# A change to a kernel

A Trainium2 kernel in raw Bass. Each change is traced through the code before it is run; then its result is given, and at the end why.

## The inputs

From the reference program:

~~~python
D_MODEL = 1024
BATCH = 1
SEQ = 256
DEPTH = 2
D_FF = 2816
RET_HEADS = 4
RET_QK_DIM = 128
RET_V_DIM = 128
RET_CHUNK = 128
MLA_HEADS = 8
MLA_NOPE = 64
MLA_ROPE = 32
MLA_V = 64
Q_LORA = 256
KV_LORA = 128
Q_BLOCK = 128
ROPE_THETA = 10000.0
EPS = 1e-6
RET_Q_W = RET_HEADS * RET_QK_DIM
RET_V_W = RET_HEADS * RET_V_DIM
IN_SPLITS = [RET_Q_W, RET_Q_W, RET_V_W, RET_V_W, Q_LORA, KV_LORA, MLA_ROPE]
IN_WIDTH = sum(IN_SPLITS)
IN_OFFSETS = list(np.cumsum(IN_SPLITS)[:-1])
MIX_WIDTH = RET_HEADS * RET_V_DIM + MLA_HEADS * MLA_V
DEPTH_2 = 1
GRID_W = 64
ATTN_HEADS = 8
ATTN_KV_HEADS = 2
GQA_GROUP = ATTN_HEADS // ATTN_KV_HEADS
HEAD_DIM = 64
ROPE_AXIS_DIM = HEAD_DIM // 2
HGRN_HEADS = 4
HGRN_DK = 128
HGRN_DV = 128
HGRN_CHUNK = 32
HGRN_SCALE = HGRN_DK ** -0.5
N_GROUPS = 4
EXPERTS_PER_GROUP = 8
N_EXPERTS = N_GROUPS * EXPERTS_PER_GROUP
TOP_K = 2
D_EXPERT = 512
ATTN_Q_W = ATTN_HEADS * HEAD_DIM
ATTN_KV_W = ATTN_KV_HEADS * HEAD_DIM
HGRN_K_W = HGRN_HEADS * HGRN_DK
def setup_inputs(seed=0):
    out = dict(first_inputs(seed))
    for name, value in second_inputs(seed + 1).items():
        if name != "x":
            out[name + "_2"] = value
    return out
def setup_inputs(seed=0):
    import zlib
    import numpy as np
    out = dict(_drawn_inputs(seed))
    spreads = {}
    factors = {'ret_head_norm': 3.318,
     'q_lat_norm': 7.483,
     'kv_lat_norm': 6.282,
     'qn_nope': 5.081,
     'qn_rope': 8.0,
     'kn_nope': 8.0,
     'kn_rope': 8.0,
     'g_mix_2': 3.902,
     'q_norm_2': 8.0,
     'k_norm_2': 8.0,
     'hgrn_norm_2': 18.97,
     'lb_fwd_2': 3.49,
     'lb_bwd_2': 3.903,
     'b_router_group_2': 30.456,
     'b_router_expert_2': 64.0,
     'g_ffn_2': 8.0,
     'w_router_group_2': 3.465,
     'w_router_expert_2': 3.402,
     'w_exp_gate_2': 3.228,
     'w_exp_up_2': 3.019,
     'w_exp_down_2': 3.013}
    for name, (base, spread) in spreads.items():
        noise = np.random.default_rng([zlib.crc32(name.encode()), seed]).standard_normal(out[name].shape)
        drawn = base * np.exp(spread * noise) if base else spread * noise
        out[name] = __import__('jax').numpy.asarray(drawn.astype(out[name].dtype))
    for name, factor in factors.items():
        out[name] = (out[name] * factor).astype(out[name].dtype)
    return out
~~~

## The kernel

This version passes the check below. Parts that the changes do not touch are left out, as marked.

~~~python
import math
from contextlib import ExitStack
import numpy as np
import concourse.bass as bass
from concourse import mybir
ACT = mybir.ActivationFunctionType
ALU = mybir.AluOpType
F32 = mybir.dt.float32
F32R = mybir.dt.float32r
I32 = mybir.dt.int32
AX = mybir.AxisListType.X
P = 128
D = 1024
S = 256
T = S // P
KC = D // P
# ... lines 17 to 26 left out
MH, NOPE, ROPE = 8, 64, 32
# ... lines 28 to 31 left out
AH, AKV, AD = 8, 2, 64
GH, GD, GC = 4, 128, 32
# ... lines 34 to 37 left out
NG, EG, NE, FE = 4, 8, 32, 512
BS = 32
Q = P // BS
MAXB = 2 * S // BS + NE
FK = FE // P
LOGITS = NG + NE
# ... lines 44 to 46 left out
def constants():
# ... lines 48 to 59 left out
    same = np.arange(P)[:, None] // GC == np.arange(P)[None, :] // GC
# ... lines 61 to 68 left out
    before = np.triu(np.ones((P, P)), 1)
    square = np.concatenate([before, np.ones((P, P))], axis=1).astype(np.float32)
    return {"route": np.ascontiguousarray(route), "square": square, "axial": np.ascontiguousarray(axial.astype(np.float32)), "reach": reach, "carry": np.ascontiguousarray(carry),
            "ident": np.eye(P, dtype=np.float32), "decay": decay.astype(np.float32),
# ... lines 73 to 75 left out
def program(nc, a, out, stages):
    with ExitStack() as ctx:
# ... lines 78 to 83 left out
        def at(name, shape, kb, dt=F32):
            return nc.alloc_sbuf_tensor_at(name, shape, dt, offset=base + int(kb * KB))
# ... lines 86 to 88 left out
        x = at("x", [P, T, D], 96)
        xn = at("xn", [P, T, D], 104)
        hboth = at("hboth", [P, KC, 2, S], 112, F32R)
        hhi, hlo = hboth[:, :, 0, :], hboth[:, :, 1, :]
        gain = at("gain", [P, D], 108)
# ... lines 94 to 96 left out
        gcols = at("gcols", [P, len(NORMS), KC], 207)
# ... lines 98 to 168 left out
        ident = at("ident", [P, P], 192)
# ... lines 170 to 184 left out
        expert_gu = [at(f"expert_gu{e}", [P, KC, Q, 2 * P], kb) for e, kb in enumerate((0, 48, 144))]
        expert_dn = [at(f"expert_dn{e}", [P, FK, D], kb + 32) for e, kb in enumerate((0, 48, 144))]
        kept_gu = [at(f"kept_gu{n}", [P, w, Q, 2 * P], kb) for n, (w, kb) in enumerate([(2, 128), (2, 136), (2, 96), (2, 112)])]
        hcol = at("hcol", [P, KC, S], 112)
        sink = at("sink", [P, D], 194.75)
        logits = at("logits", [P, T, LOGITS], 120)
        pick = at("pick", [P, T, 2, NE], 120.5)
        both = at("both", [P, T, NE], 122)
        place = at("place", [P, T, 2, NE], 122.25)
        e8 = at("e8", [P, T, NE], 122.75)
        g4 = at("g4", [P, T, 6, NG], 123)
        x8 = at("x8", [P, T, 6, EG], 123.25)
        blocks = at("blocks", [P, 3, NE], 123.75)
        fcum = at("fcum", [P, NE + 1], 125)
        cum = at("cum", [P, NE + 1], 124.25, I32)
        one = at("one", [P, T, 12], 124.5)
        diag = at("diag", [P, 8, P], 194.75)
        y_sb = at("y_sb", [P, D // Q], 206)
        h_e = at("h_e", [P, KC, BS], 121)
        e_th = at("e_th", [P, FE // Q], 202.25)
        e_sg = at("e_sg", [P, FE // Q], 202.75)
        e_hid = at("e_hid", [P, FE // Q], 126)
# ... lines 207 to 212 stand in the diff
        route = at("route", [P, 2 * NE + 2 * (MAXB + 1) + S // BS - 1], 192.5)
        square = at("square", [P, 2 * P], 193.5)
        rows4 = at("rows4", [P, 4, S], 194.75)
        give = at("give", [P, S], 198.75)
        give2 = at("give2", [P, S], 127)
        rel = at("rel", [P, 2 * T, MAXB + 1], 201.4375)
        pos_i = at("pos_i", [P, T], 205, I32)
        ang = at("ang", [P, T, NF], 142)
        turns = at("turns", [P, T, NF], 143)
        freq = at("freq", [P, NF], 144)
        sums = at("sums", [P, 2, MH, T], 205.25)
        bank = [ctx.enter_context(nc.psum_tensor(f"bank{i}", [P, 512], F32)) for i in range(8)]
        Y = bank[0:4]
        G_, U_ = bank[4:8:2], bank[5:8:2]
        TR = [bank[6], bank[7], bank[4], bank[5]]
        raw_landed = [[sem(f"raw_landed{p}{j}") for j in range(3)] for p in range(2)]
        hi_ready = sem("hi_ready")
        lo_ready = sem("lo_ready")
        split_used = sem("split_used")
        x_loaded = sem("x_loaded")
        consts_loaded = sem("consts_loaded")
# ... lines 234 to 257 left out
        x_ready = sem("x_ready")
        squares_ready = sem("squares_ready")
        xn_ready = sem("xn_ready")
# ... lines 261 to 343 left out
        logits_done = sem("logits_done")
        logits_copied = sem("logits_copied")
        expin_ready = sem("expin_ready")
        expout_ready = sem("expout_ready")
# ... lines 348 to 361 left out
        gathered = sem("gathered")
        he_ready = sem("he_ready")
# ... lines 364 to 392 left out
        def turned(i):
            return KC * i
# ... lines 395 to 471 left out
        def _(sp):
            sp.dma_start(ident[:], a["ident"]).then_inc(x_loaded, 16)
# ... lines 474 to 479 left out
            def ffn_batch(i, par, cols, wait):
                _, l, n = plan[i][0]
                wg, wu, wd = (a[f"ffn{n}_w_{w}"] for w in ("gate", "up", "down"))
                for j in range(3):
# ... lines 484 to 488 left out
                    else:
                        src = wd[l, bass.ds(cols * 2 * P, 2 * P), :].rearrange("(h p) n -> p h n", p=P)
                        dst = raw[:, par, j, :].rearrange("p (h n) -> p h n", n=D)
# ... lines 492 to 520 left out
            def gate_up(e, j, used):
                src = a["exp_gu"][bass.ds(e, 1), :, :].rearrange("e p n -> p (e n)")
                dst = expert_gu[j][:].rearrange("p k q n -> p (k q n)")
                n = KC * Q * P
# ... lines 525 to 532 left out
            if moe:
# ... lines 534 to 546 left out
                def kept_part(n, done):
                    c = slice(n * 4 * Q * P, (n + 1) * 4 * Q * P)
                    sp.dma_start(kept_gu[n][:].rearrange("p k q n -> p (k q n)"), a["exp_gu"][KEPT, :, c]).then_inc(done, 16)
                def gate_up_part(e, j, k0, k1, done):
                    c = slice(k0 * 2 * Q * P, k1 * 2 * Q * P)
# ... lines 552 to 583 left out
                sp.wait_ge(logits_done, 2)
                kept_part(3, kept_rest_landed)
                sp.wait_ge(squares_ready, 2 * (last + 1) + 2)
                sp.wait_ge(xn_ready, T)
                sp.wait_ge(logits_done, 4)
# ... lines 589 to 599 left out
            for t in range(T):
                for h in range(2):
                    if not moe:
                        sp.wait_ge(x_ready, 4 * len(stages) - 2 * (T - 1 - t))
                    elif h == 0:
                        sp.wait_ge(x_ready, 4 * len(plan) + t + 1)
                    else:
                        sp.wait_ge(xn_ready, 2 * T + t + 1)
                    sp.dma_start(out[0, t * P:(t + 1) * P, h * 512:(h + 1) * 512],
                                 (xn if moe else x)[:, t, h * 512:(h + 1) * 512]).then_inc(stored, 16)
            sp.wait_ge(stored, 32 * T)
        @block.gpsimd
        def _(gp):
# ... lines 613 to 624 left out
            for i, (st, b, m) in enumerate(plan):
                if st[0] == "mix2":
                    gp.wait_ge(x_ready, 4 * (i - 1))
# ... lines 628 to 646 left out
                if st[0] == "mid":
                    if last_mid is not None:
                        gp.wait_ge(x_ready, 4 * last_mid + 4)
# ... lines 650 to 689 left out
            if moe:
                gp.wait_ge(msc_ready, MH * kinds("mid") + 8)
                for dst, src in [
                    (w_router[:], a["router"]),
# ... lines 694 to 699 left out
                gp.dma_start(gain[:], a["g_ffn_2"][0:1, :].broadcast_to([P, D])).then_inc(tables_loaded, 16)
                rsqrt(T, nr[:, 0, :])
        @block.scalar
        def _(act):
            def split_hi(st, par, value, job, half, m, slot, inc=1):
# ... lines 705 to 708 left out
                nc.scalar.activation(slot_view(whi, slot, src), src, ACT.Copy).then_inc(hi_ready, inc)
            def norm_columns(i):
                if i == 0:
                    act.wait_ge(rest_loaded, 32)
                for k in range(KC):
# ... lines 714 to 716 left out
            def norm_square(i, t):
                act.wait_ge(x_ready, 4 * i + 2 * t - 2) if i else act.wait_ge(rest_loaded if t else x_loaded, 32)
                nc.scalar.activation(xn[:, t, :], x[:, t, :], ACT.Square,
                                     accum_out=small[:, 0, t:t + 1]).then_inc(squares_ready, 1)
            def row_scale(i):
                act.wait_ge(rcol_made, rcol_index(i) + 1)
                nc.scalar.activation(rcol[:], bank[7 if plan[i][0][0] == "mix2" else 0][:, 0:S], ACT.Copy).then_inc(rcol_ready, 1)
# ... lines 724 to 727 left out
            def ffn(i):
# ... lines 729 to 733 left out
                def window(c, o, r, last=False):
                    k = o // 2
                    act.wait_ge(split_used, OPEN + m - 4 + 3 * c)
                    nc.scalar.activation(gate_b[:, o % 2, :], G_[o % 2][:, S:2 * S], ACT.Copy).then_inc(lows_copied, 1)
# ... lines 738 to 740 left out
                    nc.scalar.activation(up_b[:, o % 2, :], U_[o % 2][:, S:2 * S], ACT.Copy).then_inc(lows_copied, 1)
                    act.wait_ge(actf_ready, base + c + 1)
                    nc.scalar.activation(act_hi[:, o % 2, :], act_f[:, o % 2, :], ACT.Copy).then_inc(acthi_ready, 1)
# ... lines 744 to 768 left out
            def mixer(i):
# ... lines 770 to 774 left out
                def turned_heads(o, t):
                    if o:
                        act.wait_ge(gkq_ready, 2 * z + 2)
                    for hh in range(2):
# ... lines 779 to 783 left out
                        else:
                            ins = nc.scalar.activation(dst, src, ACT.Copy)
                        ins.then_inc(mT_ready, 1)
                def turned_rows(o):
                    for t in range(T):
                        act.wait_ge(rtr_ready, 4 * z + 2 * o + t + 1)
                        nc.scalar.activation(qkT[o][:, :, t * P:(t + 1) * P],
                                             bank[(0, 1)[o] + 2 * t][:].rearrange("p (h c) -> p h c", c=P),
                                             ACT.Copy).then_inc(qkT_ready, 1)
# ... lines 793 to 801 left out
                def turned_weights(j):
                    for g in range(2):
                        act.wait_ge(ptr_ready, 8 * z + 2 * j + g + 1)
                        nc.scalar.activation(probT[j % 2][:, g, :], bank[(4, 6)[j % 2] + g][:, 0:3 * P], ACT.Copy).then_inc(pT_ready, 1)
                def high(j):
                    act.wait_ge(pv_ready, 4 * z + j + 1)
                    nc.scalar.activation(ymhi[:, j, :], bank[(4, 6)[j % 2]][:, 0:S], ACT.Copy).then_inc(ymhi_ready, 1)
# ... lines 809 to 816 left out
                for t in range(T):
                    act.wait_ge(lattr_ready, 2 * z + t + 1)
                    nc.scalar.activation(lat_hi[:, :, t * P:(t + 1) * P],
                                         bank[4 + t][:, 0:LAT].rearrange("p (k c) -> p k c", c=P),
                                         ACT.Copy).then_inc(lathi_ready, 1)
                splits(13)
                product(5)
                for t in range(T):
                    for h in range(2):
                        nc.scalar.activation(q[:, t, h * LAT:(h + 1) * LAT], bank[1 - t + 2 * h][:, 0:LAT], ACT.Copy).then_inc(q_ready, 1)
# ... lines 827 to 837 left out
                for t in range(T):
                    for h in range(2):
                        nc.scalar.activation(vm[:, t, h * S:(h + 1) * S].rearrange("p (h d) -> p h d", d=NOPE),
                                             bank[4 + 2 * t + h][:].rearrange("p (h d) -> p h d", d=P)[:, :, NOPE:P],
                                             ACT.Copy).then_inc(vm_ready, 1)
# ... lines 843 to 880 left out
                for t in range(T):
                    act.wait_ge(yrt_ready, 2 * z + t + 1)
                    nc.scalar.activation(hhi[:, 0:4, t * P:(t + 1) * P], bank[5 + 2 * t][:].rearrange("p (k c) -> p k c", c=P),
                                         ACT.Copy).then_inc(yrhi_ready, 1)
                splits(35)
            def mixer2(i):
# ... lines 887 to 916 left out
                def state_rows(d):
                    for t in range(T):
                        act.wait_ge(kst_ready, 2 * d + t + 1)
                        nc.scalar.activation(g_ksr[:, t, :], bank[2 + t][:], ACT.Copy).then_inc(ksr_ready, 1)
# ... lines 921 to 934 left out
                def turned_weights(j):
                    act.wait_ge(ptr_ready, 8 * kinds("mid") + 2 * j + 1)
                    nc.scalar.activation(a_pT[j][:, 0, :], bank[2 + 2 * (j % 2)][:], ACT.Copy).then_inc(apTa_ready, 1)
                def high(g, k0, k1, cols, src):
                    act.wait_ge(yt_ready, g + 1)
                    nc.scalar.activation(hhi[:, k0:k1, cols], src[:].rearrange("p (k c) -> p k c", k=k1 - k0), ACT.Copy).then_inc(yhi_ready, 1)
# ... lines 941 to 994 left out
                for g in range(3):
                    act.wait_ge(atr_ready, g + 1)
                    if g == 0:
                        nc.scalar.activation(aT_k[:], bank[2][:, 0:S], ACT.Copy).then_inc(aT_ready, 1)
                        nc.scalar.activation(aT_q[:, 0, :], bank[2][:, S:2 * S], ACT.Copy).then_inc(aT_ready, 1)
                    else:
                        nj = 2 if g == 1 else 1
                        nc.scalar.activation(aT_q[:, 2 * g - 1:2 * g - 1 + nj, :],
                                             bank[2 + g][:, 0:nj * S].rearrange("p (j c) -> p j c", c=S),
                                             ACT.Copy).then_inc(aT_ready, 1)
# ... lines 1005 to 1022 left out
                weights(3)
                splits(46)
                turned_weights(2)
                splits(47)
                turned_weights(3)
                splits(48)
                for g in range(2):
                    high(2 + g, 2 * g, 2 * g + 2, slice(0, S), bank[2 + g])
                splits(50)
                for c in range(2):
                    for t in range(T):
                        high(4 + 2 * c + t, 4 - 4 * c, 8 - 4 * c, slice(t * P, (t + 1) * P), bank[4 + 2 * c + t])
                    splits((53, 59)[c])
            def experts(i):
                n = turned(i)
                for t in range(T):
                    act.wait_ge(x_ready, 4 * i + 2 * t - 2)
                    if t:
                        act.wait_ge(squares_ready, 2 * i + 1)
                    nc.scalar.activation(sink[:], x[:, t, :], ACT.Square, accum_out=small[:, 0, t:t + 1]).then_inc(squares_ready, 1)
                    for h in range(2 if t == 0 else 1):
# ... lines 1044 to 1051 stand in the diff
                    nc.scalar.activation(xn[:, t, :], xn[:, t, :], ACT.Identity, scale=nr[:, 0, t:t + 1]).then_inc(xn_ready, 1)
                act.wait_ge(expin_ready, 1)
                nc.scalar.activation(g4[:, :, 1, :], g4[:, :, 0, :], ACT.Exp).then_inc(expout_ready, 1)
                act.wait_ge(expin_ready, 2)
                nc.scalar.activation(x8[:, :, 1, 0:1], x8[:, :, 0, 0:1], ACT.Exp).then_inc(expout_ready, 1)
                act.wait_ge(picks_ready, 2)
                for v_ in range(2):
                    for t in range(T):
                        ins = nc.scalar.activation(diag[:, 2 * (2 + v_) + t, :], ident[:], ACT.Identity, scale=one[:, t, 10 + v_:11 + v_])
                ins.then_inc(expout_ready, 1)
                for o in range(2):
                    act.wait_ge(rows_done, o + 1)
                    nc.scalar.activation(rows4[:, 2 - 2 * o:4 - 2 * o, :].rearrange("p v c -> p (v c)"), bank[7][:],
                                         ACT.Copy).then_inc(rows_ready, 1)
                act.wait_ge(cum_ready, 1)
                total = act.value_load(cum[0:1, NE:NE + 1], min_val=NE, max_val=MAXB)
                with act.Fori(0, total) as k:
                    act.wait_ge(gu_done, k + 1)
                    nc.scalar.activation(e_th[:], bank[4][:, 0:P], ACT.Tanh, scale=0.5).then_inc(eth_ready, 1)
                    act.wait_ge(ydown_done, k + 1)
                    nc.scalar.activation(y_sb[:], bank[5][:, 0:D // Q], ACT.Copy).then_inc(y_copied, 1)
                for t in range(T):
                    act.wait_ge(y_ready, ends_of(i) + 2 * t + 2)
                    nc.scalar.activation(xn[:, t, 512:1024], Y[2 * t + 1][:], ACT.Copy).then_inc(xn_ready, 1)
# ... lines 1076 to 1096 left out
        def _(dve):
# ... lines 1098 to 1134 left out
            def norm_columns(i):
                if i == 0:
                    dve.wait_ge(rest_loaded, 32)
                for k in range(KC):
# ... lines 1139 to 1142 left out
            def norm_mean(i):
                dve.wait_ge(squares_ready, 2 * i + 2)
                root([mean_eps(0, T, D)])
# ... lines 1146 to 1162 left out
            def update_row(i, scale, t):
                for h in range(2):
                    result(i, t, h)
                    by = nr[:, scale, t:t + 1] if isinstance(scale, int) else scale
                    nc.vector.scalar_tensor_tensor(x[:, t, h * 512:(h + 1) * 512], Y[2 * t + h][:], by,
                                                   x[:, t, h * 512:(h + 1) * 512],
                                                   ALU.mult, ALU.add).then_inc(x_ready, 1)
# ... lines 1170 to 1398 left out
            def mixer2(i):
# ... lines 1400 to 1634 left out
                nc.vector.tensor_tensor(w_router[:], w_router[:], gcols[:, i + 1, :].rearrange("p (k o) -> p k o", o=1).broadcast_to([P, KC, LOGITS]),
# ... lines 1636 to 1638 left out
                for t in range(T):
                    update_row(i, 0.5, t)
                    if t == 0:
                        dve.wait_ge(x_ready, 4 * i + 2)
                        nc.vector.tensor_tensor(xn[:, 0, :], x[:, 0, :], gain[:], ALU.mult).then_inc(xn_ready, 1)
            def experts(i):
                low = route[:, 0:NE]
                c = NE
                first_slot = route[:, c:c + MAXB + 1]
                c += MAXB + 1
                slot_of = route[:, c:c + MAXB + 1]
                c += MAXB + 1
                c += S // BS - 1
                ROUNDER = 1.5 * 2.0 ** 23
                iota = route[:, c:c + NE]
                V = nc.vector
                def value(j, t=slice(0, T)):
                    return one[:, t, j:j + 1]
                def first_of(hit, tmp, width, o):
                    ids = low[:, 0:width].rearrange("p (o w) -> p o w", o=1).broadcast_to([P, T, width])
                    link(V.tensor_tensor(tmp, hit, ids, ALU.mult))
                    link(V.tensor_reduce(value(o), tmp, AX, ALU.min))
                    link(V.tensor_tensor(hit, ids, value(o).broadcast_to([P, T, width]), ALU.is_equal))
                n = turned(i)
                dve.wait_ge(tr_ready, n + 4)
# ... lines 1664 to 1673 stand in the diff
                                              ALU.mult, ALU.add) for t in range(T)])
                V.memset(blocks[:, 2, :], ROUNDER)
                V.memset(fcum[:, 0:1], 0.0)
                V.memset(cum[:, 0:1].bitcast(F32), 0.0)
                def groups(w):
                    return w.rearrange("p t (g e) -> p t g e", g=NG)
                gl = logits[:, :, 0:NG]
                ge, gh, gt = (g4[:, :, o, :] for o in (1, 2, 3))
                link(V.tensor_reduce(value(0), gl, AX, ALU.max))
                V.tensor_tensor(g4[:, :, 0, :], gl, value(0).broadcast_to([P, T, NG]), ALU.subtract).then_inc(expin_ready, 1)
                link(V.tensor_tensor(gh, gl, value(0).broadcast_to([P, T, NG]), ALU.is_equal))
                first_of(gh, gt, NG, 3)
                in_group = gh.rearrange("p t (g o) -> p t g o", o=1).broadcast_to([P, T, NG, EG])
                link(V.tensor_tensor(groups(e8[:]), groups(logits[:, :, NG:]), in_group, ALU.mult))
                xs, h1, h2, tm = (x8[:, :, o, :] for o in (5, 2, 3, 4))
                link(V.tensor_reduce(xs, e8[:].rearrange("p t (g e) -> p t e g", g=NG), AX, ALU.add))
                link(V.tensor_reduce(value(4), xs, AX, ALU.max))
                link(V.tensor_tensor(h1, xs, value(4).broadcast_to([P, T, EG]), ALU.is_equal))
                first_of(h1, tm, EG, 6)
                link(V.scalar_tensor_tensor(tm, h1, -1e30, xs, ALU.mult, ALU.add))
                link(V.tensor_reduce(value(7), tm, AX, ALU.max))
                V.tensor_tensor(x8[:, :, 0, 0:1], value(7), value(4), ALU.subtract).then_inc(expin_ready, 1)
                link(V.tensor_tensor(h2, tm, value(7).broadcast_to([P, T, EG]), ALU.is_equal))
                first_of(h2, tm, EG, 8)
                link(*[V.tensor_tensor(groups(pick[:, :, e, :]), in_group,
# ... lines 1699 to 1707 stand in the diff
                V.tensor_scalar(value(10), value(9), 0.5, None, ALU.mult)
                V.scalar_tensor_tensor(value(11), second, 0.5, value(9), ALU.mult, ALU.mult).then_inc(picks_ready, 1)
                dve.wait_ge(counts_done, 1)
                before_me = bank[5][:, 0:T * NE].rearrange("p (t n) -> p t n", t=T)
                V.tensor_tensor(hits[:, 0:T, :], iota.rearrange("p (o s) -> p o s", o=1).broadcast_to([P, T, BS]),
                                before_me[:, :, 0:1].broadcast_to([P, T, BS]), ALU.is_equal).then_inc(take_step, 1)
                dve.wait_ge(take_step, 1)
                V.tensor_tensor(take[:], hits[:, 0:T, :], both[:, :, 0:1].broadcast_to([P, T, BS]), ALU.mult).then_inc(take_ready, 1)
                dve.wait_ge(counts_done, 2)
                link(V.tensor_scalar(blocks[:, 0, :], bank[7][:, 0:NE], 1.0, (BS - 1) / 2, ALU.max, ALU.add))
# ... lines 1718 to 1723 stand in the diff
                link(V.tensor_tensor(place[:], pick[:], e8[:].rearrange("p t (o n) -> p t o n", o=1).broadcast_to([P, T, 2, NE]), ALU.mult))
                link(V.tensor_reduce(one[:, :, 2:4], place[:], AX, ALU.add))
                link(V.tensor_tensor(rel[:].rearrange("p (t e) m -> p t e m", e=2),
                                     one[:, :, 2:4].rearrange("p t (e o) -> p t e o", o=1).broadcast_to([P, T, 2, MAXB + 1]),
                                     first_slot.rearrange("p (a o m) -> p a o m", a=1, o=1).broadcast_to([P, T, 2, MAXB + 1]), ALU.subtract))
                def tokens_to_slots(kk, value_):
                    V.tensor_tensor(hits[:], iota.rearrange("p (o s) -> p o s", o=1).broadcast_to([P, 2 * T, BS]),
                                    rel[:, :, kk].broadcast_to([P, 2 * T, BS]), ALU.is_equal).then_inc(take_step, 1)
# ... lines 1732 to 1741 stand in the diff
                ins.then_inc(diag_ready, 1)
                dve.wait_ge(rows_ready, 2)
                total = dve.value_load(cum[0:1, NE:NE + 1], min_val=NE, max_val=MAXB)
                with dve.Fori(0, total) as k:
                    tokens_to_slots(bass.ds(k + 1, 1), k + 2)
                    dve.wait_ge(eth_ready, k + 1)
                    V.scalar_tensor_tensor(e_sg[:], e_th[:], 1.0, bank[4][:, 0:P], ALU.add, ALU.mult).then_inc(block_step, 1)
                    dve.wait_ge(block_step, k * 3 + 1)
                    V.tensor_tensor(e_hid[:], e_sg[:], bank[4][:, P:2 * P], ALU.mult).then_inc(block_step, 1)
                    dve.wait_ge(block_step, k * 3 + 2)
                    V.transpose(e_hidT[:].rearrange("p k s -> p (k s)"), e_hid[:]).then_inc(ehid_ready, 1)
                    slots_to_columns(k + 2)
                    dve.wait_ge(given, k + 1)
                    V.scalar_tensor_tensor(give[:], rows4[:, 0, :], slot_of[:, bass.ds(k, 1)], rows4[:, 2, :], ALU.is_equal, ALU.mult)
                    V.scalar_tensor_tensor(give2[:], rows4[:, 1, :], slot_of[:, bass.ds(k, 1)], rows4[:, 3, :],
                                           ALU.is_equal, ALU.mult).then_inc(block_step, 1)
                    dve.wait_ge(block_step, k * 3 + 3)
                    V.tensor_tensor(give[:], give[:], give2[:], ALU.add).then_inc(give_ready, 1)
                for t in range(T):
                    dve.wait_ge(y_ready, ends_of(i) + 2 * t + 1)
                    V.tensor_copy(xn[:, t, 0:512], Y[2 * t][:]).then_inc(x_ready, 1)
# ... lines 1763 to 1799 left out
        def _(pe):
# ... lines 1801 to 1807 left out
            def norm_columns(i):
                for g in range(2):
                    for t in range(T):
                        if i:
                            pe.wait_ge(x_ready, 4 * (i - 1) + 2 * t + g + 1)
                        elif t:
                            pe.wait_ge(rest_loaded, 32)
                        for k in range(4 * g, 4 * g + 4):
                            ins = nc.tensor.transpose(turned_bank(i, k)[:, (k % 2) * S + t * P:(k % 2) * S + (t + 1) * P],
                                                      x[:, t, k * P:(k + 1) * P], ident[:])
                            if t == T - 1:
                                ins.then_inc(tr_ready, 1)
            def row_scale(i):
                pe.wait_ge(rb_ready, T * rcol_index(i) + T)
                for t in range(T):
                    ins = nc.tensor.matmul(bank[7 if plan[i][0][0] == "mix2" else 0][:, t * P:(t + 1) * P], rb[:, t, :], ident[:],
                                           start=True, stop=True)
                ins.then_inc(rcol_made, 1)
            def ffn(i):
# ... lines 1827 to 1832 left out
                def low_products(out_, wl, mm, used):
                    pe.wait_ge(lo_ready, mm + 1)
                    for k in range(KC):
                        ins = nc.tensor.matmul(out_[:, 0:S], wl[:, k, :], hhi[:, k, :], start=False, stop=k == KC - 1,
                                               skip_group_check=True)
                    ins.then_inc(split_used, used)
                def gate_up(o, mg, mu, sg_, su_, scale=False):
                    for e, (mm, slot) in enumerate([(mg, sg_), (mu, su_)]):
# ... lines 1841 to 1845 left out
                        for k in range(KC):
                            high_product(out_, wh, k)
                        low_products(out_, wl, mm, 1)
                def first_gate_up(mg, mu):
                    gate, up = ((G_[0], *parts(mg), mg, 1), (U_[0], *parts(mu), mu, 2))
                    for both in ([(gate,), (up,)] if i == 0 else [(gate, up)]):
                        for _, _, _, mm, _ in both:
                            pe.wait_ge(hi_ready, mm + 1)
                        for k in range(KC):
# ... lines 1855 to 1885 left out
            def mixer(i):
# ... lines 1887 to 1908 left out
                def turn_rows(o):
                    for t in range(T):
                        for h in range(RH):
                            ins = nc.tensor.transpose(bank[(0, 1)[o] + 2 * t][:, h * P:(h + 1) * P], rows[:, o, t, h * P:(h + 1) * P], ident[:])
                        ins.then_inc(rtr_ready, 1)
                def turn_heads(o, t):
                    for hh in range(2):
                        for h in range(4):
                            ins = nc.tensor.transpose(bank[(4, 6)[t] + hh][0:QD, h * P:(h + 1) * P],
                                                      (q, kf)[o][:, t, (4 * hh + h) * QD:(4 * hh + h + 1) * QD], ident[:])
# ... lines 1919 to 1931 left out
                def turn_weights(j):
                    for g in range(2):
                        pe.wait_ge(share_ready, 8 * z + 2 * j + g + 1)
                        for o in range(3):
                            ins = nc.tensor.transpose(bank[(4, 6)[j % 2] + g][:, o * P:(o + 1) * P],
                                                      prob[j % 2][:, g, o * P:(o + 1) * P], ident[:])
                        ins.then_inc(ptr_ready, 1)
                def weigh(j):
                    pe.wait_ge(pT_ready, 8 * z + 2 * j + 2)
                    o = bank[(4, 6)[j % 2]]
                    for g in range(2):
                        p_, c = slice(NOPE * g, NOPE * (g + 1)), slice((2 * j + g) * NOPE, (2 * j + g + 1) * NOPE)
                        nc.tensor.matmul(o[p_, 0:S], vm[:, 0, c], probT[j % 2][:, g, 0:S], start=True, stop=False,
                                         tile_position=(0, NOPE * g), skip_group_check=True)
                        ins = nc.tensor.matmul(o[p_, P:S], vm[:, 1, c], probT[j % 2][:, g, S:3 * P], start=False, stop=True,
                                               tile_position=(0, NOPE * g), skip_group_check=True)
# ... lines 1948 to 1960 left out
                for t in range(T):
                    for k in range(3):
                        ins = nc.tensor.transpose(bank[4 + t][:, k * P:(k + 1) * P], latn[:, t, k * P:(k + 1) * P], ident[:])
# ... lines 1964 to 2042 left out
                for t in range(T):
                    pe.wait_ge(yret_ready, 2 * z + t + 1)
                    for k in range(4):
                        ins = nc.tensor.transpose(bank[5 + 2 * t][:, k * P:(k + 1) * P], yr[:, t, k * P:(k + 1) * P], ident[:])
# ... lines 2047 to 2065 left out
            def mixer2(i):
# ... lines 2067 to 2102 left out
                def state_rows(d):
                    pe.wait_ge(ex2_ready, 4 * d + 3)
                    for t in range(T):
                        for h in range(GH):
                            ins = nc.tensor.transpose(bank[2 + t][:, h * P:(h + 1) * P], g_z[d][:, h, t * P:(t + 1) * P], ident[:])
# ... lines 2108 to 2125 left out
                def chunk_products(d, part):
                    t = part if d == 0 else 1 - part
                    some = [n % CPT for n in range(NCH) if n // CPT == t and n != (NCH - 1 if d == 0 else 0)]
                    for h in range(GH):
                        c = slice(h * GD, (h + 1) * GD)
                        for j in some:
                            pj = slice(GC * j, GC * (j + 1))
                            ins = nc.tensor.matmul(bank[2 + j][:, c], g_ksr[pj, t, c], g_v[pj, t, c], start=True, stop=True,
                                                   tile_position=(GC * j, 0))
                    ins.then_inc(kv2_ready, 1)
                def across(d, part):
# ... lines 2137 to 2139 left out
                    for h in range(GH):
                        c = slice(h * GD, (h + 1) * GD)
                        for s_ in range(max(4 * part, 1), 4 * part + 4):
                            n = s_ if d == 0 else NCH - 1 - s_
                            j = n % CPT
                            ins = nc.tensor.matmul(bank[t][GC * j:GC * (j + 1), c], g_l[d][:, h, n * GC:(n + 1) * GC],
                                                   state[d][s_ - 1][:, c], start=False, stop=False, tile_position=(0, GC * j),
                                                   skip_group_check=True)
                    ins.then_inc(o2_ready if d and part else inter_done, 1)
                def turn_heads():
                    pe.wait_ge(aqk_ready, 2)
                    for g, parts in enumerate((((4, 0), (0, 1)), ((1, 0), (2, 1)), ((3, 0),))):
                        for j, o in parts:
                            for t in range(T):
                                ins = nc.tensor.transpose(bank[2 + g][:, o * S + t * P:o * S + (t + 1) * P],
                                                          aqkv[:, t, j * P:(j + 1) * P], ident[:])
                        ins.then_inc(atr_ready, 1)
                def match(j):
                    for t in range(T):
                        for G in range(AKV):
                            g = slice(AD * G, AD * (G + 1))
                            ins = nc.tensor.matmul(bank[2 + 2 * (j % 2) + G][:, t * S:(t + 1) * S], aT_q[g, j, t * P:(t + 1) * P],
                                                   aT_k[g, :], start=True, stop=True, tile_position=(AD * G, 0))
                            if t == T - 1:
                                ins.then_inc(msc_ready, 1)
                def turn_weights(j):
                    for G in range(AKV):
                        pe.wait_ge(ashare_ready, 2 * j + G + 1)
                        for k in range(2):
                            for t in range(T):
                                ins = nc.tensor.transpose(bank[2 + 2 * (j % 2) + G][:, k * S + t * P:k * S + (t + 1) * P],
                                                          a_pr[j % 2][:, G, t, k * P:(k + 1) * P], ident[:])
                        ins.then_inc(ptr_ready, 1)
                def turn_rows(src, ready, value, banks, o=0):
                    for t in range(T):
                        pe.wait_ge(ready, value + t)
                        for k in range(4):
                            ins = nc.tensor.transpose(banks[t][:, k * P:(k + 1) * P], src[:, t, k * P:(k + 1) * P], ident[:])
# ... lines 2178 to 2244 left out
                for jj in range(2):
                    for j in range(2):
                        for k in range(2):
                            for G in range(AKV):
                                g = slice(AD * G, AD * (G + 1))
                                ins = nc.tensor.matmul(bank[2 + jj][g, j * S:(j + 1) * S], aqkv[:, k, 640 + G * AD:640 + (G + 1) * AD],
                                                       a_pT[2 * jj + j][:, G, k * S:(k + 1) * S], start=k == 0, stop=k == 1,
                                                       tile_position=(0, AD * G))
# ... lines 2253 to 2272 left out
                            wh, wl = (w[:, mm % SLOTS, :].rearrange("p (k n) -> p k n", n=512) for w in (whi, wlo))
                            for kk in range(2):
                                k = 2 * half + kk
                                s_ = slice(t * P, (t + 1) * P)
                                ins = three(Y[2 * t + c][:], hhi[:, k, s_], hlo[:, k, s_], wh[:, kk, :], wl[:, kk, :], False, k == 3, True)
                            if t == T - 1:
                                use(ins, 28 + c, half)
                            elif half:
                                ins.then_inc(y_ready, 1)
            def experts(i):
                for t in range(T):
                    for h in range(2):
                        pe.wait_ge(x_ready, 4 * (i - 1) + 2 * t + h + 1)
                        for k in range(4):
                            ins = nc.tensor.transpose(TR[2 * t + h][:, k * P:(k + 1) * P],
                                                      x[:, t, (4 * h + k) * P:(4 * h + k + 1) * P], ident[:])
                        ins.then_inc(tr_ready, 1)
                for t in range(T):
                    if t == 0:
                        pe.wait_ge(hhi_ready, turned(i) + 2)
                    else:
# ... lines 2294 to 2301 stand in the diff
                    ins = nc.tensor.transpose(bank[4][:, t * LOGITS:(t + 1) * LOGITS], logitsT[0:LOGITS, t * P:(t + 1) * P],
                                              ident[0:LOGITS, 0:LOGITS])
                ins.then_inc(logits_done, 1)
                for t in range(T):
                    for h in range(2):
                        ins = nc.tensor.matmul(Y[2 * t + h][:], ident[:], x[:, t, h * 512:(h + 1) * 512], start=True, stop=False,
                                               skip_group_check=True)
                ins.then_inc(logits_done, 1)
                def scatter(part, last):
                    for t, q_ in (((0, 0), (0, 2), (1, 1), (1, 3)), ((0, 1), (0, 3), (1, 0), (1, 2)))[part]:
                        rows_ = slice(BS * q_, BS * (q_ + 1))
                        ins = nc.tensor.matmul(Y[2 * t + q_ // 2][:, (q_ % 2) * S:(q_ % 2 + 1) * S], give[rows_, t * P:(t + 1) * P],
                                               y_sb[rows_, :], start=False, stop=last, tile_position=(BS * q_, 0),
                                               skip_group_check=True)
                        if last:
                            ins.then_inc(y_ready, 1)
                    return ins
                before, ones = square[:, 0:P], square[:, P:2 * P]
                pe.wait_ge(picks_ready, 1)
                nc.tensor.matmul(bank[5][:, 0:NE], before, both[:, 0, :], start=True, stop=True)
                nc.tensor.matmul(bank[5][:, NE:2 * NE], ones, both[:, 0, :], start=True, stop=False)
                nc.tensor.matmul(bank[5][:, NE:2 * NE], before, both[:, 1, :], start=False, stop=True).then_inc(counts_done, 1)
                nc.tensor.matmul(bank[7][:, 0:NE], ones, both[:, 0, :], start=True, stop=False)
                nc.tensor.matmul(bank[7][:, 0:NE], ones, both[:, 1, :], start=False, stop=True).then_inc(counts_done, 1)
                def rows(o):
                    nc.tensor.matmul(bank[7][:], ones, diag[:, 4 - 4 * o:8 - 4 * o, :].rearrange("p v c -> p (v c)"),
                                     start=True, stop=True).then_inc(rows_done, 1)
                def gather():
                    for t in range(T):
                        for q_ in range(Q):
                            ins = nc.tensor.matmul(bank[6][BS * q_:BS * (q_ + 1), 0:D // Q], take[:, t, :],
                                                   xn[:, t, q_ * (D // Q):(q_ + 1) * (D // Q)], start=t == 0, stop=t == 1,
                                                   tile_position=(0, BS * q_))
                    ins.then_inc(gathered, 1)
                pe.wait_ge(take_ready, 1)
                pe.wait_ge(xn_ready, 2 * T)
                gather()
                pe.wait_ge(consts_loaded, 32 + 16 * 8)
                def scatter_and_gather(k):
                    pe.wait_ge(give_ready, k + 1)
                    pe.wait_ge(y_copied, k + 1)
                    scatter(0, False).then_inc(half_given, 1)
                    pe.wait_ge(take_ready, k + 2)
                    gather()
                    pe.wait_ge(half_given, k + 1)
                    scatter(1, False).then_inc(given, 1)
                def ring_gu(j):
                    return lambda c, q_: expert_gu[j][:, c, q_, :]
                def kept_weights(c, q_):
                    return kept_gu[c // 2][:, c % 2, q_, :]
                def block_of(k, gu, gu_has, rest_has, j, landed, between, first=False):
                    pe.wait_ge(*gu_has)
                    pe.wait_ge(he_ready, k + 1)
                    for c in range(KC):
                        if c == KC // 2:
                            ins.then_inc(gu_half_done, 1)
# ... lines 2358 to 2364 stand in the diff
                        if first and c == KC - 2:
                            pe.wait_ge(diag_ready, 1)
                            pe.wait_ge(rows_ready, 1)
                            rows(1)
                        for q_ in range(Q):
                            ins = nc.tensor.matmul(bank[4][BS * q_:BS * (q_ + 1), 0:2 * P], h_e[:, c, :], gu(c, q_),
                                                   start=c == 0, stop=c == KC - 1, tile_position=(0, BS * q_))
                    ins.then_inc(gu_done, 1)
                    if not between:
                        scatter_and_gather(k)
                    if first:
                        pe.wait_ge(rows_ready, 2)
                    pe.wait_ge(down_landed[j], landed)
                    pe.wait_ge(ehid_ready, k + 1)
                    for c in range(FK):
                        for q_ in range(Q):
                            ins = nc.tensor.matmul(bank[5][BS * q_:BS * (q_ + 1), 0:D // Q], e_hidT[:, c, :],
                                                   expert_dn[j][:, c, q_ * (D // Q):(q_ + 1) * (D // Q)],
                                                   start=c == 0, stop=c == FK - 1, tile_position=(0, BS * q_))
                    ins.then_inc(ydown_done, 1)
                def expert(e, j, round_, between=False, first=False, gu_j=None):
# ... lines 2386 to 2412 left out
            nc.tensor.transpose(bank[0][:, 0:P], ident[:], ident[:]).then_inc(split_used, OPEN)
# ... lines 2414 to 2421 left out
def kernel(**inputs):
# ... lines 2423 to 2430 left out
    gu = np.stack([w.reshape(NE, Q, KC, BS, Q, P).transpose(0, 1, 3, 2, 4, 5) for w in (gate, up)], axis=5)
    arrays["exp_gu"] = np.ascontiguousarray(gu.reshape(NE, P, 2 * KC * FE))
    arrays["exp_dn"] = np.ascontiguousarray(down.reshape(NE, Q, FK, BS, D).transpose(0, 1, 3, 2, 4).reshape(NE, P, FK * D))
    router = np.concatenate([group, expert], axis=1)
    arrays["router"] = np.ascontiguousarray(router.reshape(KC, P, LOGITS).transpose(1, 0, 2))
    norms = np.stack([np.asarray(inputs[n])[i // 3 if i < 6 else 0] for i, n in enumerate(NORMS)])
    heads = np.asarray(inputs["w_attn_branch_2"]).reshape(1, AKV, AH // AKV, AD, D)
    arrays["w_attn_branch_2"] = np.ascontiguousarray(heads.transpose(0, 2, 1, 3, 4).reshape(1, AH * AD, D))
    arrays["gcols"] = np.ascontiguousarray(norms.reshape(len(NORMS), KC, P).transpose(2, 0, 1))
# ... lines 2440 to 2442 left out
    out = nc.dram_tensor("out", (1, S, D), F32, kind="ExternalOutput").ap()
# ... lines 2444 to 2446 left out
~~~

## The check

Each version is built for the chip and then run in the instruction-level simulator with its race detector on. The run must end, and the outputs must be finite and agree with the reference within bounds. A version can fail by a data race, a semaphore race, a deadlock, NaN or inf, wrong values, a read of memory that it has not written, or a refusal by the build. The simulator fills memory that was never written with NaN and refuses most reads of bytes that still belong to an earlier tile.

## Change 1, to the kernel above

~~~diff
--- before.py
+++ after.py
@@ -207,6 +207,7 @@
         e_hidT = at("e_hidT", [P, FK, BS], 126.5)
         take = at("take", [P, T, BS], 125.75)
         logitsT = at("logitsT", [P, S], 127)
+        logits_odd = at("logits_odd", [P, S], 202.25)
         hits = at("hits", [P, 2 * T, BS], 125.25)
         w_router = at("w_router", [P, KC, LOGITS], 200)
         b_router = at("b_router", [P, LOGITS], 201.25)
@@ -1044,8 +1045,10 @@
                         act.wait_ge(tr_ready, n + 2 * t + h + 1)
                         nc.scalar.activation(hcol[:, 4 * h:4 * h + 4, t * P:(t + 1) * P],
                                              TR[2 * t + h][:].rearrange("p (k c) -> p k c", c=P), ACT.Copy).then_inc(hhi_ready, 1)
-                act.wait_ge(logits_done, 1)
-                nc.scalar.activation(logitsT[0:LOGITS, 0:P], bank[6][0:LOGITS, 0:P], ACT.Copy).then_inc(logits_copied, 1)
+                for t in range(T):
+                    act.wait_ge(logits_done, t + 1)
+                    nc.scalar.activation(logits_odd[0:LOGITS, t * P:(t + 1) * P], bank[6 + t][64:64 + LOGITS, 0:P],
+                                         ACT.Copy).then_inc(expout_ready, 1)
                 act.wait_ge(root_ready, roots_by(i) + 1)
                 act.wait_ge(xn_ready, T)
                 for t in range(T):
@@ -1664,10 +1667,14 @@
                 V.tensor_copy(hcol[:, 4:8, P:S], TR[3][:].rearrange("p (k c) -> p k c", c=P)).then_inc(hlo_ready, 1)
                 dve.wait_ge(squares_ready, 2 * i + 2)
                 root([mean_eps(0, T, D)])
-                dve.wait_ge(logits_done, 2)
-                V.tensor_copy(logitsT[0:LOGITS, P:S], bank[7][0:LOGITS, 0:P]).then_inc(logits_copied, 1)
-                dve.wait_ge(x_ready, 4 * i)
-                V.tensor_tensor(xn[:, 1, :], x[:, 1, :], gain[:], ALU.mult).then_inc(xn_ready, 1)
+                for t in range(T):
+                    if t:
+                        dve.wait_ge(x_ready, 4 * i)
+                        V.tensor_tensor(xn[:, 1, :], x[:, 1, :], gain[:], ALU.mult).then_inc(xn_ready, 1)
+                    dve.wait_ge(logits_done, t + 1)
+                    dve.wait_ge(expout_ready, t + 1)
+                    V.tensor_tensor(logitsT[0:LOGITS, t * P:(t + 1) * P], bank[6 + t][0:LOGITS, 0:P],
+                                    logits_odd[0:LOGITS, t * P:(t + 1) * P], ALU.add).then_inc(logits_copied, 1)
                 dve.wait_ge(root_ready, roots[0])
                 dve.wait_ge(logits_done, 3)
                 link(*[V.scalar_tensor_tensor(logits[:, t, :], bank[4][:, t * LOGITS:(t + 1) * LOGITS], nr[:, 0, t:t + 1], b_router[:],
@@ -1699,9 +1706,9 @@
                                        x8[:, :, 2 + e, :].rearrange("p t (o e) -> p t o e", o=1).broadcast_to([P, T, NG, EG]), ALU.mult)
                        for e in range(2)])
                 V.tensor_tensor(both[:], pick[:, :, 0, :], pick[:, :, 1, :], ALU.add).then_inc(picks_ready, 1)
-                dve.wait_ge(expout_ready, 1)
+                dve.wait_ge(expout_ready, T + 1)
                 link(V.tensor_reduce(value(1), ge, AX, ALU.add))
-                dve.wait_ge(expout_ready, 2)
+                dve.wait_ge(expout_ready, T + 2)
                 second = x8[:, :, 1, 0:1]
                 link(V.scalar_tensor_tensor(value(9), second, 1.0, value(1), ALU.add, ALU.mult))
                 link(V.reciprocal(value(9), value(9)))
@@ -1718,6 +1725,10 @@
                 link(V.tensor_scalar(blocks[:, 1, :], blocks[:, 0, :], 1.0 / BS, ROUNDER, ALU.mult, ALU.add))
                 link(V.tensor_tensor_scan(fcum[:, 1:NE + 1], blocks[:, 1, :], blocks[:, 2, :], 0.0, ALU.add, ALU.subtract))
                 V.tensor_copy(cum[:, 1:NE + 1], fcum[:, 1:NE + 1]).then_inc(cum_ready, 1)
+                def slots_to_columns(value_):
+                    dve.wait_ge(gathered, value_)
+                    V.transpose(h_e[:].rearrange("p k s -> p (k s)"), bank[6][:, 0:D // Q]).then_inc(he_ready, 1)
+                slots_to_columns(1)
                 first_block = fcum[:, 0:NE].rearrange("p (o n) -> p o n", o=1).broadcast_to([P, T, NE])
                 link(V.scalar_tensor_tensor(e8[:], first_block, float(BS), bank[5][:, 0:T * NE].rearrange("p (t n) -> p t n", t=T),
                                             ALU.mult, ALU.add))
@@ -1732,10 +1743,6 @@
                     dve.wait_ge(take_step, value_)
                     by_token = hits[:].rearrange("p (t e) s -> p t e s", e=2)
                     V.tensor_tensor(take[:], by_token[:, :, 0, :], by_token[:, :, 1, :], ALU.add).then_inc(take_ready, 1)
-                def slots_to_columns(value_):
-                    dve.wait_ge(gathered, value_)
-                    V.transpose(h_e[:].rearrange("p k s -> p (k s)"), bank[6][:, 0:D // Q]).then_inc(he_ready, 1)
-                slots_to_columns(1)
                 for v, col in enumerate((2, 3)):
                     for t in range(T):
                         ins = V.tensor_scalar(diag[:, 2 * v + t, :], ident[:], one[:, t, col:col + 1], None, ALU.mult)
@@ -2294,8 +2301,9 @@
                         pe.wait_ge(hhi_ready, turned(i) + 3)
                         pe.wait_ge(hlo_ready, turned(i) + 1)
                     for k in range(KC):
-                        ins = nc.tensor.matmul(bank[6 + t][0:LOGITS, 0:P], w_router[:, k, :], hcol[:, k, t * P:(t + 1) * P],
-                                               start=k == 0, stop=k == KC - 1)
+                        o = 64 * (k % 2)
+                        ins = nc.tensor.matmul(bank[6 + t][o:o + LOGITS, 0:P], w_router[:, k, :], hcol[:, k, t * P:(t + 1) * P],
+                                               start=k < 2, stop=k >= KC - 2, tile_position=(0, o))
                     ins.then_inc(logits_done, 1)
                 pe.wait_ge(logits_copied, 2)
                 for t in range(T):
@@ -2358,7 +2366,7 @@
                             if between:
                                 scatter_and_gather(k)
                             if first:
-                                pe.wait_ge(expout_ready, 3)
+                                pe.wait_ge(expout_ready, T + 3)
                                 pe.wait_ge(cum_ready, 1)
                                 rows(0)
                             pe.wait_ge(*rest_has)
~~~

### Trace

1. The hunks in order.
   - (a) `logits_odd`, [128, 256] fp32, is placed at 202.25 KB.
   - (b) ACT: the copy bank 6 -> `logitsT` goes. Two copies of bank 6+t, partitions 64..99, into `logits_odd` come in, each incrementing `expout_ready`.
   - (c) DVE: the copy from bank 7 becomes two adds (bank 6+t rows 0..35 plus `logits_odd`) into `logitsT`, both incrementing `logits_copied`. The `xn[:, 1, :]` product now sits between them.
   - (d) DVE waits on `expout_ready` become 3 and 4.
   - (e) `slots_to_columns` and its first call move to just after `cum_ready`.
   - (f) is the removal at the old place of (e).
   - (g) PE: router matmuls alternate between output partitions 0 and 64.
   - (h) PE's `expout_ready` wait becomes 5.

2. Bytes of `logits_odd`: 256*4 = 1 KiB, so 202.25..203.25. `rel` has 4*49*4 = 784 B, 201.4375..202.203, and ends below it. `b_router` ends near 201.39. `e_th` is 202.25..202.75 and `e_sg` 202.75..203.25, exactly the same range. Could `e_th` be written too early? ACT writes it after `gu_done` >= 1. PE raises that after its `pe.wait_ge(logits_copied, 2)`, and `logits_copied` 2 is raised by the second DVE add, the last reader. The e_sg write comes later still, after `eth_ready`. Some allocations are left out, so a hidden tenant of this KiB cannot be checked; no printed tensor other than those two lies there.

3. The matmuls in (g). For k=0, o=0: output partitions 0..35, start. For k=1, o=64: partitions 64..99, start. For k=2..5 neither start nor stop. For k=6 and 7, stop. Does the start at k=1 clear the bits of the first group? The Trainium skill's PSUM page gives the zero region as bank × the quadrants written: M=36 rounds up to 64 partitions, so quadrants 0-1 and quadrants 2-3. They are disjoint. Column position 64 matches the output start, and 36 columns fit in the 64 left. Interleaved groups in one bank without `skip_group_check` also occur in `gather()`, on distinct partitions, so this is a form the passing kernel already has.

4. `ins.then_inc(logits_done, 1)` hangs on k=7, an odd matmul, while DVE reads the even rows last written by k=6. The tensor engine page of the Trainium skill states that matmuls complete in program order, so k=6 has landed when k=7 signals. Each count therefore covers both halves.

5. The bank contents before (g): bank 6 is TR[0] and bank 7 is TR[1], both read by ACT as hhi +1 and +2. PE waits `turned(i) + 2` before t=0. For t=1 it waits hhi +3 and hlo +1. Both banks are free by then.

6. ACT's new copies. Input is PSUM partitions 64..99, fp32; output is SBUF partitions 0..35, fp32. ACT can read PSUM, and an operand's partitions are its own dim 0. The Trainium skill does not say that input and output must start on the same partition. t=0 waits `logits_done` 1, t=1 waits 2. While ACT reads bank 6, PE writes bank 7: different banks. Does DVE touch the bank at the same time? It waits `expout_ready` t+1, so its read follows ACT's, and it lies in other quadrants anyway.

7. The DVE adds. in0 is PSUM and in1 is SBUF, so only one PSUM input, with both starting at partition 0. The output is `logitsT` rows 0..35, columns 0..127 then 128..255, which together cover what PE transposes. `logits_odd` is written at these rows and columns by ACT before each read, through `expout_ready` 1 and 2.

8. Is there a cycle? DVE: hlo copy, squares wait, root, `logits_done` 1, `expout_ready` 1, add; then `x_ready` 4i, the xn product (`xn_ready` 2), `logits_done` 2, `expout_ready` 2, add. ACT reaches its copies after the squares and hcol copies, which need no DVE act of this part. PE's t=1 needs hlo, issued before DVE's first `logits_done` wait here. ACT's `xn_ready` T wait stands after both copies, and DVE's second xn product needs only `expout_ready` 1. The chain runs forward.

9. The removed wait in ACT was only `logits_done` 1, kept in the loop. The xn product overwrites `gain`: xn is 104..112 and gain 108..112, the same elements in place. Its position shifts by one add, with the same `x_ready` wait, and the later ACT read still waits `xn_ready` T.

10. `expout_ready` counts: copies 1, 2; Exp of g4 gives 3; Exp of x8 gives 4; the last `diag` activation gives 5. DVE waits T+1 = 3 and T+2 = 4, and PE waits T+3 = 5. Only ACT increments in the printed lines, in order, so no other increment can satisfy a wait. PE's later bank 6 and bank 7 writes follow `picks_ready`, hence both adds and both ACT copies.

11. SP: `logits_done` 2 still releases `hcol` (112..120) to `kept_gu[3]`; all router matmuls, both halves, are done at 2. The total of 4 is unchanged: two router, one transpose, one identity.

12. The moved `slots_to_columns(1)`. It waits `gathered` 1. PE's `gather()` needs `take_ready` 1, raised before `counts_done` 2 in DVE's order, and `xn_ready` 4, made by DVE's two products and ACT's two scalings. None of these depends on the DVE instructions now behind the call. No deadlock results.

13. What does the earlier `he_ready` let loose? `h_e` is 121..122; `pick` ends at 121.0, `both` starts at 122, so live `pick` and `both` stay intact. PE starts block 0 into bank 4, whose logits DVE has already consumed. DVE's `first_block` operation still reads bank 5; PE writes bank 5 only after `ehid_ready` 1, produced inside the DVE loop. `rows(0)` writes bank 7 after `cum_ready` 1, which follows DVE's read of bank 7 through the linked scan chain. `rows(1)` still waits `diag_ready`. Bank 6 is rewritten only after `take_ready` 2, later in DVE's order than the transpose.

14. In the loop, `slots_to_columns(k + 2)` is called with the function defined above. For k=0 it waits `gathered` 2, for k=1 it waits 3, for the last k = total-1 it waits total+1. The first call still consumes 1, so counts are as before. `take` is rewritten only after the `gathered` 1 wait.

15. Values: even-k plus odd-k sums equal the full 1024-long dot product apart from fp32 rounding order. The error is of rounding size, with no term lost or doubled.

16. Weighing: no fault follows from the printed lines. The riskiest new access is DVE's read of `logits_odd` and the bank beside ACT; `dve.wait_ge(expout_ready, t + 1)` closes it. A residual doubt is an unprinted tensor in 202.25..203.25. The forecast is a pass.

Verdict before the run: it passes the check (chance of passing: 85 in 100).

### Result

The version passed the check. It also gave the right result on a Trainium2 chip.

## Why change 1 passed

A near version failed with a data race:

~~~text
PsumBankConflict: PSUM bank conflict (core 0): PE WRITE(bank4) and the earlier PE WRITE(bank4) both use PSUM bank 4, partitions 0-31, and nothing orders them: the earlier instruction is PE instruction #6217 and engine PE is only synchronized with PE instructions through #6208. PSUM collision: two Tensor Engine matmuls from different row tiles (stationary operands at SBUF partitions 0 and 64, tiling mode 64x128) write the same PSUM bank quadrant (partitions 0-127 and 0-127) without ordering. The PE array runs different row tiles of one tiling mode concurrently; on trn2 this is NRT error 1004 (PSUM_COLLISION) at 4 or more fp32 columns per matmul and silently wrong sums at 1-2 columns.
[cut]
~~~

From that version to this one (the hunks that bear on the fault; 3 others are left out):

~~~diff
--- before.py
+++ after.py
@@ -1047,6 +1048,6 @@
                 for t in range(T):
                     act.wait_ge(logits_done, t + 1)
-                    nc.scalar.activation(logitsT[64:64 + LOGITS, t * P:(t + 1) * P], bank[6 + t][64:64 + LOGITS, 0:P],
-                                         ACT.Copy).then_inc(logits_copied, 1)
+                    nc.scalar.activation(logits_odd[0:LOGITS, t * P:(t + 1) * P], bank[6 + t][64:64 + LOGITS, 0:P],
+                                         ACT.Copy).then_inc(expout_ready, 1)
                 act.wait_ge(root_ready, roots_by(i) + 1)
                 act.wait_ge(xn_ready, T)
@@ -1667,10 +1668,12 @@
                 dve.wait_ge(squares_ready, 2 * i + 2)
                 root([mean_eps(0, T, D)])
-                dve.wait_ge(logits_done, 1)
-                V.tensor_copy(logitsT[0:LOGITS, 0:P], bank[6][0:LOGITS, 0:P]).then_inc(logits_copied, 1)
-                dve.wait_ge(x_ready, 4 * i)
-                V.tensor_tensor(xn[:, 1, :], x[:, 1, :], gain[:], ALU.mult).then_inc(xn_ready, 1)
-                dve.wait_ge(logits_done, 2)
-                V.tensor_copy(logitsT[0:LOGITS, P:S], bank[7][0:LOGITS, 0:P]).then_inc(logits_copied, 1)
+                for t in range(T):
+                    if t:
+                        dve.wait_ge(x_ready, 4 * i)
+                        V.tensor_tensor(xn[:, 1, :], x[:, 1, :], gain[:], ALU.mult).then_inc(xn_ready, 1)
+                    dve.wait_ge(logits_done, t + 1)
+                    dve.wait_ge(expout_ready, t + 1)
+                    V.tensor_tensor(logitsT[0:LOGITS, t * P:(t + 1) * P], bank[6 + t][0:LOGITS, 0:P],
+                                    logits_odd[0:LOGITS, t * P:(t + 1) * P], ALU.add).then_inc(logits_copied, 1)
                 dve.wait_ge(root_ready, roots[0])
                 dve.wait_ge(logits_done, 3)
@@ -2303,9 +2306,8 @@
                                                start=k < 2, stop=k >= KC - 2, tile_position=(0, o))
                     ins.then_inc(logits_done, 1)
-                for t in range(T):
-                    pe.wait_ge(logits_copied, 2 * t + 2)
-                    for o in (0, 64):
-                        ins = nc.tensor.matmul(bank[4][:, t * LOGITS:(t + 1) * LOGITS], logitsT[o:o + LOGITS, t * P:(t + 1) * P],
-                                               ident[o:o + LOGITS, o:o + LOGITS], start=o == 0, stop=o > 0, tile_position=(o, 0))
+                pe.wait_ge(logits_copied, 2)
+                for t in range(T):
+                    ins = nc.tensor.transpose(bank[4][:, t * LOGITS:(t + 1) * LOGITS], logitsT[0:LOGITS, t * P:(t + 1) * P],
+                                              ident[0:LOGITS, 0:LOGITS])
                 ins.then_inc(logits_done, 1)
                 for t in range(T):
~~~

The change splits the router product into two partial sums in one bank, even k at partitions 0 to 35 and odd k at 64 to 99, so the halves must be joined again. The join is where it could most easily have broken. Here it happens on DVE: ACT brings the odd half down to `logits_odd[0:LOGITS, ...]`, and `V.tensor_tensor(logitsT[0:LOGITS, ...], bank[6 + t][0:LOGITS, 0:P], logits_odd[...], ALU.add)` runs after `dve.wait_ge(expout_ready, t + 1)`. PE then needs one transpose per t from partition 0, so bank 4 gets its logits from a single row tile.

The near version left the odd half in `logitsT[64:64 + LOGITS]` and let PE add it, with two matmuls into the same columns of `bank[4]`, at `tile_position=(o, 0)` for o = 0 and 64. The message names that pair: stationary operands at SBUF partitions 0 and 64, one bank, nothing ordering them. The rule, in the message and on the PSUM page, is that different row tiles may not write one bank quadrant at once.

The router matmuls themselves differ only in column tile, `tile_position=(0, o)`, which that page permits on disjoint partitions of one bank.

The trace in hindsight. The forecast was right. Steps 3 and 7 decided it: disjoint quadrants for the two partial sums, and a DVE add ordered after ACT's copy.

Recounted: `rel` is 4*49*4 = 784 B, ending near 202.203; `logits_odd` ends at 203.25; `expout_ready` runs 1 to 5.

Step 3 argued through the start flags and did not quote the column-tile rule for simultaneous writes. The trace also did not note that the later PE step into bank 4 stays in one row tile, which is where the near version broke.

Step 2's doubt over an unprinted tensor rested on left-out lines; the pass removes it for the simulator. Step 6's partition shift, 64 to 0 on ACT, is settled by the build, the run and the stated chip result.

To carry over. When a matmul is split over PE tiles, check how the halves are joined: column tiles may share a bank on disjoint partitions, but two row tiles of one tiling mode writing the same bank quadrant need an ordering between them, even on the one PE queue.
